# Software-pipelining the expert passes: the last normalisation of a pass now runs inside the next pass, across all engines

A Trainium2 kernel in raw Bass, reviewed for correctness before it was run.

## The reference

~~~python
import jax, jax.numpy as jnp
from jax import lax
import numpy as np
D_MODEL = 1024
BATCH = 1
SEQ = 512
DEPTH = 1
RWKV_HEADS = 8
RWKV_HEAD_DIM = 64
RWKV_WIDTH = RWKV_HEADS * RWKV_HEAD_DIM
DECAY_LORA = 32
ICLR_LORA = 32
VRES_LORA = 32
GATE_LORA = 96
SGU_GROUPS = 4
SGU_WIDTH = 256
SGU_CHUNK = 128
CONV_WIDTH = 256
CONV_KERNEL = 31
N_BRANCHES = 3
OFF_R = 0
OFF_K = OFF_R + RWKV_WIDTH
OFF_V = OFF_K + RWKV_WIDTH
OFF_WL = OFF_V + RWKV_WIDTH
OFF_AL = OFF_WL + DECAY_LORA
OFF_GL = OFF_AL + ICLR_LORA
RWKV_COLS = OFF_GL + GATE_LORA
OFF_SGU = RWKV_COLS
OFF_CONV = OFF_SGU + 2 * SGU_WIDTH
OFF_GATE = OFF_CONV + 2 * CONV_WIDTH
IN_COLS = OFF_GATE + N_BRANCHES * D_MODEL
OFF_VRES = IN_COLS
N_EXPERTS = 32
N_GROUPS = 4
EXPERTS_PER_GROUP = N_EXPERTS // N_GROUPS
TOP_K = 2
D_EXPERT = 512
EXPERT_BLOCK = 256
ALPHA = (2 * DEPTH) ** 0.25
BETA = (8 * DEPTH) ** -0.25
LN_EPS = 1e-5
GN_EPS = 64e-5
kernel_name = 'hybrid_rwkv7_sgu_conformer_grouped_moe'
def layer_norm(x, g, b):
    xf = x.astype(jnp.float32)
    mu = jnp.mean(xf, axis=-1, keepdims=True)
    var = jnp.mean(jnp.square(xf - mu), axis=-1, keepdims=True)
    return ((xf - mu) * lax.rsqrt(var + LN_EPS)).astype(x.dtype) * g + b
def token_shift_mix(p, mu):
    prev = jnp.pad(p, ((0, 0), (1, 0), (0, 0)))[:, :-1]
    return p + (prev - p) * mu
def wkv7_scan(r, decay, k, v, a, b):
    bsz, _, h, n = r.shape
    def step(state, inp):
        r_t, w_t, k_t, v_t, a_t, b_t = inp
        sa = jnp.einsum('bhvk,bhk->bhv', state, a_t)
        state = (state * w_t[:, :, None, :] + sa[..., None] * b_t[:, :, None, :]
                 + v_t[..., None] * k_t[:, :, None, :])
        return state, jnp.einsum('bhvk,bhk->bhv', state, r_t)
    xs = tuple(jnp.moveaxis(t, 1, 0) for t in (r, decay, k, v, a, b))
    _, y = lax.scan(step, jnp.zeros((bsz, h, n, n), jnp.float32), xs)
    return jnp.moveaxis(y, 0, 1)
def rwkv7_branch(r, k, v, wl, al, gl, w0, w_up, a0, a_up, g_up, k_k, k_a, r_k, gn_g, gn_b, w_o):
    f32 = jnp.float32
    bsz, seq, _ = r.shape
    def heads(t):
        return t.astype(f32).reshape(bsz, seq, RWKV_HEADS, RWKV_HEAD_DIM)
    w_log = -jax.nn.softplus(-(w0 + jnp.tanh(wl) @ w_up)) - 0.5
    decay = jnp.exp(-jnp.exp(heads(w_log)))
    iclr = jax.nn.sigmoid(a0 + al @ a_up)
    gate = jax.nn.sigmoid(gl) @ g_up
    kk = heads(k * k_k)
    kk = kk / jnp.maximum(jnp.sqrt(jnp.sum(kk * kk, axis=-1, keepdims=True)), 1e-12)
    kh = heads(k * (1 + (iclr - 1) * k_a))
    rh, vh, ah = heads(r), heads(v), heads(iclr)
    y = wkv7_scan(rh, decay, kh, vh, -kk, kk * ah)
    mu = jnp.mean(y, axis=-1, keepdims=True)
    var = jnp.mean(jnp.square(y - mu), axis=-1, keepdims=True)
    hn = (RWKV_HEADS, RWKV_HEAD_DIM)
    yn = (y - mu) * lax.rsqrt(var + GN_EPS) * gn_g.astype(f32).reshape(hn) + gn_b.astype(f32).reshape(hn)
    bonus = jnp.sum(rh * kh * r_k.astype(f32), axis=-1, keepdims=True) * vh
    out = (yn + bonus).reshape(bsz, seq, RWKV_WIDTH).astype(r.dtype) * gate
    return out @ w_o
def sgu_branch(pb, ln_g, ln_b, w_s, b_s, w_o):
    z = jax.nn.gelu(pb, approximate=False)
    u, v = z[..., :SGU_WIDTH], z[..., SGU_WIDTH:]
    v = layer_norm(v, ln_g, ln_b)
    bsz, seq, _ = v.shape
    vg = v.reshape(bsz, seq // SGU_CHUNK, SGU_CHUNK, SGU_GROUPS, SGU_WIDTH // SGU_GROUPS)
    causal = jnp.tril(jnp.ones((SGU_CHUNK, SGU_CHUNK), dtype=bool))
    w_c = jnp.where(causal, w_s, 0)
    mixed = jnp.einsum('gpq,bcqgd->bcpgd', w_c, vg) + jnp.transpose(b_s)[:, :, None]
    return (u * mixed.reshape(bsz, seq, SGU_WIDTH)) @ w_o
def conv_branch(pc, dw_kernel, dw_bias, ln_g, ln_b, w_o):
    h = pc[..., :CONV_WIDTH] * jax.nn.sigmoid(pc[..., CONV_WIDTH:])
    h = lax.conv_general_dilated(
        h, dw_kernel[:, None, :], window_strides=(1,), padding=[(CONV_KERNEL - 1, 0)],
        dimension_numbers=('NWC', 'WIO', 'NWC'), feature_group_count=CONV_WIDTH) + dw_bias
    h = jax.nn.silu(layer_norm(h, ln_g, ln_b))
    return h @ w_o
def grouped_moe(x, router_w, router_b, w_gate, w_up, w_down):
    bsz, seq, d = x.shape
    t = bsz * seq
    xf = x.reshape(t, d)
    scores = jax.nn.sigmoid((xf @ router_w).astype(jnp.float32))
    sel = (scores + router_b.astype(jnp.float32)).reshape(t, N_GROUPS, EXPERTS_PER_GROUP)
    group_score = jnp.sum(lax.top_k(sel, TOP_K)[0], axis=-1)
    grp = jnp.argmax(group_score, axis=-1)
    sel_in = jnp.take_along_axis(sel, grp[:, None, None], axis=1)[:, 0]
    _, local = lax.top_k(sel_in, TOP_K)
    expert = grp[:, None] * EXPERTS_PER_GROUP + local
    gate = jnp.take_along_axis(scores, expert, axis=1)
    gate = gate / jnp.sum(gate, axis=-1, keepdims=True)
    tk = t * TOP_K
    flat_e = expert.reshape(tk)
    flat_tok = jnp.repeat(jnp.arange(t, dtype=jnp.int32), TOP_K)
    flat_g = gate.reshape(tk)
    order = jnp.argsort(flat_e)
    e_sorted = flat_e[order]
    counts = jnp.bincount(flat_e, length=N_EXPERTS)
    padded = (counts + EXPERT_BLOCK - 1) // EXPERT_BLOCK * EXPERT_BLOCK
    pad_end = jnp.cumsum(padded)
    pad_start = pad_end - padded
    start = jnp.cumsum(counts) - counts
    dest = pad_start[e_sorted] + jnp.arange(tk, dtype=jnp.int32) - start[e_sorted]
    n_blocks = (tk + EXPERT_BLOCK - 1) // EXPERT_BLOCK + N_EXPERTS
    rows = n_blocks * EXPERT_BLOCK
    buf_tok = jnp.full((rows,), t, jnp.int32).at[dest].set(flat_tok[order])
    buf_gate = jnp.zeros((rows,), jnp.float32).at[dest].set(flat_g[order])
    block_expert = jnp.clip(
        jnp.searchsorted(pad_end, jnp.arange(n_blocks, dtype=jnp.int32) * EXPERT_BLOCK, side='right'),
        0, N_EXPERTS - 1)
    xb = jnp.take(xf, buf_tok, axis=0, mode='fill', fill_value=0).reshape(n_blocks, EXPERT_BLOCK, d)
    def expert_block(args):
        xblk, e = args
        h = jax.nn.silu(xblk @ w_gate[e]) * (xblk @ w_up[e])
        return h @ w_down[e]
    yb = lax.map(expert_block, (xb, block_expert)).reshape(rows, d)
    y = jnp.zeros((t, d), yb.dtype).at[buf_tok].add(yb * buf_gate[:, None].astype(yb.dtype), mode='drop')
    return y.reshape(bsz, seq, d)
def setup_inputs(seed: int = 0) -> dict:
    key = jax.random.key(seed)
    ks = iter(jax.random.split(key, 48))
    def nrm(shape, scale):
        return jax.random.normal(next(ks), shape, jnp.float32) * scale
    def uni(shape, lo, hi):
        return jax.random.uniform(next(ks), shape, jnp.float32, lo, hi)
    d, L = D_MODEL, DEPTH
    return {
        'x': nrm((BATCH, SEQ, d), 1.0),
        'w_in_first': nrm((d, IN_COLS), d ** -0.5),
        'w_in_rest': nrm((L - 1, d, IN_COLS + VRES_LORA), d ** -0.5),
        'rwkv_mu': uni((L, RWKV_COLS), 0.0, 1.0),
        'rwkv_mu_vres': uni((L - 1, VRES_LORA), 0.0, 1.0),
        'rwkv_w0': uni((L, RWKV_WIDTH), -5.0, 0.0),
        'rwkv_w_up': nrm((L, DECAY_LORA, RWKV_WIDTH), 0.5 * DECAY_LORA ** -0.5),
        'rwkv_a0': nrm((L, RWKV_WIDTH), 0.5),
        'rwkv_a_up': nrm((L, ICLR_LORA, RWKV_WIDTH), 0.5 * ICLR_LORA ** -0.5),
        'rwkv_g_up': nrm((L, GATE_LORA, RWKV_WIDTH), GATE_LORA ** -0.5),
        'rwkv_v0': nrm((L - 1, RWKV_WIDTH), 0.5),
        'rwkv_v_up': nrm((L - 1, VRES_LORA, RWKV_WIDTH), 0.5 * VRES_LORA ** -0.5),
        'rwkv_k_k': 0.85 + nrm((L, RWKV_WIDTH), 0.1),
        'rwkv_k_a': 1.0 + nrm((L, RWKV_WIDTH), 0.1),
        'rwkv_r_k': nrm((L, RWKV_HEADS, RWKV_HEAD_DIM), 0.1),
        'rwkv_gn_g': 1.0 + nrm((L, RWKV_WIDTH), 0.1),
        'rwkv_gn_b': nrm((L, RWKV_WIDTH), 0.01),
        'rwkv_w_o': nrm((L, RWKV_WIDTH, d), BETA * RWKV_WIDTH ** -0.5),
        'sgu_ln_g': 1.0 + nrm((L, SGU_WIDTH), 0.1),
        'sgu_ln_b': nrm((L, SGU_WIDTH), 0.01),
        'sgu_w': nrm((L, SGU_GROUPS, SGU_CHUNK, SGU_CHUNK), SGU_CHUNK ** -0.5),
        'sgu_b': 1.0 + nrm((L, SGU_GROUPS, SGU_CHUNK), 0.1),
        'sgu_w_o': nrm((L, SGU_WIDTH, d), BETA * SGU_WIDTH ** -0.5),
        'conv_dw': nrm((L, CONV_KERNEL, CONV_WIDTH), CONV_KERNEL ** -0.5),
        'conv_db': nrm((L, CONV_WIDTH), 0.01),
        'conv_ln_g': 1.0 + nrm((L, CONV_WIDTH), 0.1),
        'conv_ln_b': nrm((L, CONV_WIDTH), 0.01),
        'conv_w_o': nrm((L, CONV_WIDTH, d), BETA * CONV_WIDTH ** -0.5),
        'w_out': nrm((L, d, d), BETA * d ** -0.5),
        'ln1_g': 1.0 + nrm((L, d), 0.1),
        'ln1_b': nrm((L, d), 0.01),
        'router_w': nrm((d, N_EXPERTS), d ** -0.5),
        'router_b': nrm((N_EXPERTS,), 0.01),
        'moe_w_gate': nrm((L, N_EXPERTS, d, D_EXPERT), d ** -0.5),
        'moe_w_up': nrm((L, N_EXPERTS, d, D_EXPERT), d ** -0.5),
        'moe_w_down': nrm((L, N_EXPERTS, D_EXPERT, d), BETA * D_EXPERT ** -0.5),
        'ln2_g': 1.0 + nrm((L, d), 0.1),
        'ln2_b': nrm((L, d), 0.01),
    }
def reference(x, w_in_first, w_in_rest, rwkv_mu, rwkv_mu_vres, rwkv_w0, rwkv_w_up, rwkv_a0, rwkv_a_up,
              rwkv_g_up, rwkv_v0, rwkv_v_up, rwkv_k_k, rwkv_k_a, rwkv_r_k, rwkv_gn_g, rwkv_gn_b, rwkv_w_o,
              sgu_ln_g, sgu_ln_b, sgu_w, sgu_b, sgu_w_o, conv_dw, conv_db, conv_ln_g, conv_ln_b, conv_w_o,
              w_out, ln1_g, ln1_b, router_w, router_b, moe_w_gate, moe_w_up, moe_w_down, ln2_g, ln2_b):
    v_first = None
    for l in range(DEPTH):
        w_in = w_in_first if l == 0 else w_in_rest[l - 1]
        proj = x @ w_in
        pa = token_shift_mix(proj[..., :RWKV_COLS], rwkv_mu[l])
        r = pa[..., OFF_R:OFF_K]
        k = pa[..., OFF_K:OFF_V]
        v = pa[..., OFF_V:OFF_WL]
        wl = pa[..., OFF_WL:OFF_AL]
        al = pa[..., OFF_AL:OFF_GL]
        gl = pa[..., OFF_GL:RWKV_COLS]
        if l == 0:
            v_first = v
        else:
            vl = token_shift_mix(proj[..., OFF_VRES:], rwkv_mu_vres[l - 1])
            v = v + (v_first - v) * jax.nn.sigmoid(rwkv_v0[l - 1] + vl @ rwkv_v_up[l - 1])
        o_a = rwkv7_branch(r, k, v, wl, al, gl, rwkv_w0[l], rwkv_w_up[l], rwkv_a0[l], rwkv_a_up[l],
                           rwkv_g_up[l], rwkv_k_k[l], rwkv_k_a[l], rwkv_r_k[l], rwkv_gn_g[l], rwkv_gn_b[l],
                           rwkv_w_o[l])
        o_b = sgu_branch(proj[..., OFF_SGU:OFF_CONV], sgu_ln_g[l], sgu_ln_b[l], sgu_w[l], sgu_b[l], sgu_w_o[l])
        o_c = conv_branch(proj[..., OFF_CONV:OFF_GATE], conv_dw[l], conv_db[l], conv_ln_g[l], conv_ln_b[l],
                          conv_w_o[l])
        gates = jax.nn.sigmoid(proj[..., OFF_GATE:IN_COLS])
        merged = (gates[..., :D_MODEL] * o_a + gates[..., D_MODEL:2 * D_MODEL] * o_b
                  + gates[..., 2 * D_MODEL:] * o_c)
        x = layer_norm(ALPHA * x + merged @ w_out[l], ln1_g[l], ln1_b[l])
        moe_out = grouped_moe(x, router_w, router_b, moe_w_gate[l], moe_w_up[l], moe_w_down[l])
        x = layer_norm(ALPHA * x + moe_out, ln2_g[l], ln2_b[l])
    return x
_drawn_inputs = setup_inputs
def setup_inputs(seed=0):
    import zlib
    import numpy as np
    out = dict(_drawn_inputs(seed))
    spreads = {}
    factors = {'rwkv_w_up': 6.498,
     'rwkv_k_k': 3.744,
     'rwkv_gn_g': 2.758,
     'rwkv_gn_b': 24.944,
     'sgu_ln_g': 2.783,
     'sgu_ln_b': 22.682,
     'sgu_b': 2.94,
     'conv_db': 11.387,
     'conv_ln_b': 24.618,
     'ln2_b': 5.462,
     'conv_ln_g': 2.712}
    for name, (base, spread) in spreads.items():
        noise = np.random.default_rng([zlib.crc32(name.encode()), seed]).standard_normal(out[name].shape)
        drawn = base * np.exp(spread * noise) if base else spread * noise
        out[name] = __import__('jax').numpy.asarray(drawn.astype(out[name].dtype))
    for name, factor in factors.items():
        out[name] = (out[name] * factor).astype(out[name].dtype)
    return out
~~~

## The kernel before

This version passed the check below.

Parts that the change does not touch are left out, as marked.

~~~python
from contextlib import ExitStack
import numpy as np
import concourse.bass as bass
from concourse import mybir
F32 = mybir.dt.float32
I32 = mybir.dt.int32
U32 = mybir.dt.uint32
ALU = mybir.AluOpType
ACT = mybir.ActivationFunctionType
AX_X = mybir.AxisListType.X
ADD, SUB, MUL, MAX = ALU.add, ALU.subtract, ALU.mult, ALU.max
P = 128
T, D = 512, 1024
KT = D // P
TT = T // P
HD = 64
RW = 512
HP = RW // P
LORA_W, LORA_A, LORA_G = 32, 32, 96
SGU = 256
CONV, TAPS = 256, 31
OFF_WL = 3 * RW
OFF_GL = OFF_WL + LORA_W + LORA_A
OFF_SGU = OFF_GL + LORA_G
OFF_CONV = OFF_SGU + 2 * SGU
OFF_GATE = OFF_CONV + 2 * CONV
ALPHA = 2 ** 0.25
LN_EPS, GN_EPS = 1e-5, 64e-5
DECAY_SCALE = float(np.exp(-0.5))
N_EXP, GROUPS, TOPK, FE = 32, 4, 2, 512
PER_GROUP = N_EXP // GROUPS
SLOTS = 64
MORE = T * TOPK // SLOTS - 1
PASSES = N_EXP + MORE + 1
GU = KT * 2 * FE
WD = FE // P * D
CHUNK = 2 * 2 * FE
NCH = (GU + WD) // CHUNK
BIG = 1e30
MU, W0, A0, KK_, KA_, RK_, GNG, GNB, CDB, CLG, CLB, CDW = 0, 14, 18, 22, 26, 30, 34, 38, 42, 44, 46, 48
N_PAR = CDW + 2 * TAPS
CONSTS = {}
# ... lines 43 to 72 left out
TABLE = constant_table()
FILL = {"prep": 13, "turned": 2, "scores": 5, "solve": 1, "chain": 1, "y": 3, "var": 0}
EARLY_FILL = {"v_norm": 8, "conv_sum": 8, "conv_sq": 4, "conv_norm": 12}
CHUNKS = T // HD
GATE_TILES, EARLY = 3 * D // P, 4
PAIR_GATES = (GATE_TILES - EARLY) // HP
# ... lines 79 to 92 left out
TILES = column_tiles()
RING = 4
V_TILES = (4, 5)
# ... lines 96 to 113 left out
def program(nc, x_tok, xT, w_in, par, table, lora, rows, sgu_b, sgu_wT, w_o, w_out, router_w, zeros, w_gu, w_down, out):
    with ExitStack() as ctx:
        def sb(name, shape, dt=F32):
            return ctx.enter_context(nc.sbuf_tensor(name, shape, dt))
        def sem(name):
            return ctx.enter_context(nc.semaphore(name))
# ... lines 120 to 130 left out
        ARENA = 23100
# ... lines 132 to 134 left out
        proj = ctx.enter_context(nc.psum_tensor("proj", [P, 2, T], F32))
        bank = ctx.enter_context(nc.psum_tensor("bank", [P, 6, T], F32))
# ... lines 137 to 141 left out
        CLG_S, GNG_S, EPS_CONV, EPS_GN, MU_LATE = N_PAR, N_PAR + 2, N_PAR + 6, N_PAR + 7, N_PAR + 8
        WL, HALF = (slice(0, LORA_W + LORA_A), slice(P // 2, P // 2 + LORA_W + LORA_A)), T // 2
# ... lines 144 to 154 left out
        PADDED = T + TAPS - 1
# ... lines 156 to 177 left out
        KS, VS = (slice(0, HD), slice(HD, P)), (slice(HD, P), slice(0, HD))
# ... lines 179 to 181 left out
        V, AK = (per_chunk(HD) for _ in range(2))
        BR, KR = (per_chunk(P) for _ in range(2))
        L16, L16T, LX, ZT = (per_chunk(HD) for _ in range(4))
        E, ET = (arena[:, at:at + T].rearrange("p (h j n) -> p h j n", h=2, j=TT) for at in (8 * T, 10 * T))
# ... lines 186 to 199 left out
        SETS = 4
# ... lines 201 to 249 left out
        x1_dram = nc.dram_tensor("x1_rows", (T * 2, D // 2), F32).ap()
        y_dram = nc.dram_tensor("y_rows", (T * 2, D // 2), F32).ap()
# ... lines 252 to 295 left out
        s_xeTp, s_xeT, s_hp, s_silu, s_h, s_hTp, s_hT, s_yp, s_ye, s_yst, s_ylow = map(
            sem, ["xeT_psum", "xeT_out", "h_psum", "silu_ready", "h_ready", "hT_psum", "hT_out", "ye_psum", "ye_ready",
                  "lower_rows_stored", "lower_rows_in"])
        s_stat, s_pair, s_dev, s_root, s_x2 = map(sem, ["half_stats", "pair_stats_psum", "deviation_in", "deviation", "x2_ready"])
        s_base, s_sum, s_gains = sem("lower_rows_summed"), sem("rows_summed"), sem("gains_in_psum")
        s_norm2, s_y0 = sem("last_norm_steps"), sem("lower_rows_zeroed")
        block = ctx.enter_context(nc.Block())
# ... lines 303 to 375 left out
        def _(pool):
# ... lines 377 to 422 left out
            def gather(p):
                pool.tensor_copy(idx_now[:, 0:1], idx_tab[:, bass.ds(p, 1)]).then_inc(s_idx, 1)
                pool.wait_ge(s_idx, p + 1)
                pool.sem_inc(s_begun, 1)
                pool.indirect_dma_start(xe, None, x1_dram, bass.IndirectOffsetOnAxis(ap=idx_now[:, 0:1], axis=0),
                                        bounds_check=last_half_row, oob_is_err=False).then_inc(s_xe, 16)
            def next_tokens(p):
                pool.wait_ge(s_xe, p * 16 + 16)
                pool.wait_ge(s_xeTp, p + 1)
                pool.wait_ge(s_xnow, p + 1)
                gather(p + 1)
            def lower_rows(p, first=False):
                pool.tensor_copy(up_now[:, 0:1], up_tab[:, bass.ds(p, 1)]).then_inc(s_up, 1)
                pool.wait_ge(s_up, p + 1)
                if not first:
                    pool.wait_ge(s_yst, p * 16)
                pool.sem_inc(s_begun, 1)
                pool.indirect_dma_start(y_low, None, y_dram, bass.IndirectOffsetOnAxis(ap=up_now[:, 0:1], axis=0),
                                        bounds_check=last_half_row, oob_is_err=False).then_inc(s_ylow, 16)
            def scatter_lower(p):
                pool.tensor_copy(low_now[:, 0:1], low_tab[:, bass.ds(p, 1)]).then_inc(s_low, 1)
                pool.wait_ge(s_low, p + 1)
                pool.wait_ge(s_ye, p + 2)
                pool.sem_inc(s_begun, 1)
                pool.indirect_dma_start(y_dram, bass.IndirectOffsetOnAxis(ap=low_now[:, 0:1], axis=0), y_e, None,
                                        bounds_check=last_half_row, oob_is_err=False).then_inc(s_yst, 16)
            def scatter_out(p, first=False):
                if not first:
                    pool.wait_ge(s_ost, p * 16)
                pool.tensor_copy(out_now[:, 0:1], up_tab[:, bass.ds(p, 1)]).then_inc(s_outidx, 1)
                pool.wait_ge(s_outidx, p + 1)
                pool.wait_ge(s_x2, p + 1)
                pool.sem_inc(s_begun, 1)
                pool.indirect_dma_start(out_dram, bass.IndirectOffsetOnAxis(ap=out_now[:, 0:1], axis=0), x2, None,
                                        bounds_check=last_half_row, oob_is_err=False).then_inc(s_ost, 16)
            def one_pass(p, first=False):
                next_tokens(p + 1)
                scatter_lower(p)
                scatter_out(p, first)
                pool.wait_ge(s_ylow, p * 16 + 16)
                lower_rows(p + 1)
            gather(0)
            pool.wait_ge(s_more, 1)
            pool.memset(y_low, 0.0).then_inc(s_xe0, 1)
            next_tokens(0)
            pool.wait_ge(s_xe0, 2)
            pool.wait_ge(s_y0, 16 * (T // SLOTS))
            lower_rows(0, first=True)
            one_pass(0, first=True)
            with pool.Fori(1, N_EXP - 1) as i:
                one_pass(i)
            more = pool.value_load(more_i[0:1, 0:1], min_val=0, max_val=MORE)
            with pool.If(more > 0):
                with pool.Fori(0, more) as i:
                    one_pass(i + (N_EXP - 1))
            scatter_out(more + (N_EXP - 1))
            pool.wait_ge(s_ost, more * 16 + 16 * N_EXP)
            pool.wait_ge(s_yst, more * 16 + 16 * (N_EXP - 1))
            pool.wait_ge(s_ylow, more * 16 + 16 * N_EXP)
            pool.wait_ge(s_xe, more * 16 + 16 * (N_EXP + 1))
        @block.scalar
        def _(act):
            act.dma_start(par_sb[:, 0:N_PAR], par).then_inc(s_par, 16)
            act.dma_start(par_sb[WL[1], MU_LATE:MU_LATE + 2], par[WL[0], MU + 12:MU + 14]).then_inc(s_par, 16)
            state_ = {"phase": 0, "raw": 0, "seq": 0}
# ... lines 488 to 527 left out
            act.wait_ge(s_vstat, 1)
            act.activation(sgu_rs, sgu_rs, ACT.Sqrt).then_inc(s_vroot, 1)
            evac_gates(EARLY_FILL["v_norm"])
            act.wait_ge(s_lora, 2)
# ... lines 532 to 539 left out
            act.wait_ge(s_convvar, 1)
            act.activation(conv_rs, bank[:, 1, :], ACT.Sqrt, bias=par_col(EPS_CONV)).then_inc(s_convroot, 1)
            for i in range(2):
                act.wait_ge(s_convn, i + 1)
                act.wait_ge(s_scaled, 1)
                act.activation(conv_out[:, i, :], conv_sq[:, i, :], ACT.Silu, bias=par_col(CLB + i),
                               scale=par_col(CLG_S + i)).then_inc(s_convout, 1)
            evac_gates(EARLY_FILL["conv_norm"])
            act.wait_ge(s_early, 1)
            for hp in range(HP):
                take_raw()
                take_raw()
                act.wait_ge(s_z, hp + 1)
                act.activation(decay.rearrange("p (i t) -> p i t", i=2), bank[:, 0:2, 0:HALF], ACT.Sigmoid, bias=par_col(W0 + hp)).then_inc(s_decay, 1)
                act.activation(iclr.rearrange("p (i t) -> p i t", i=2), bank[:, 4:6, 0:HALF], ACT.Sigmoid, bias=par_col(A0 + hp)).then_inc(s_iclr, 1)
                act.wait_ge(s_cumlog, hp + 1)
                act.activation(cum, inv, ACT.Exp, scale=-DECAY_SCALE)
                act.activation(inv, inv, ACT.Exp, scale=DECAY_SCALE).then_inc(s_cum, 1)
                take_raw()
                act.wait_ge(s_ss, hp + 1)
                act.activation(norm, bank[:, 2, :], ACT.Sqrt).then_inc(s_norm, 1)
                evac_gates(FILL["prep"])
                act.wait_ge(s_tr, 4 * hp + 1)
# ... lines 563 to 588 left out
                for n in (8, 9):
                    evac_gates(FILL["solve"])
                out(10, (lambda g: Y1[:, g], 0))
                evac_gates(FILL["chain"] * (CHUNKS - 1))
                act.wait_ge(s_ymm, hp + 1)
                act.activation(ysq, bank[:, 3, :], ACT.Square).then_inc(s_yc, 1)
                evac_gates(FILL["y"])
                act.wait_ge(s_var, hp + 1)
                act.activation(yrs, bank[:, 1, :], ACT.Sqrt, bias=par_col(EPS_GN)).then_inc(s_yroot, 1)
                evac_gates(FILL["var"])
            for c in range(TT + 1):
                if c < TT:
                    act.wait_ge(s_lnvar, c + 1)
                    act.activation(ln_rs[:, c:c + 1], ln_rs[:, c:c + 1], ACT.Sqrt).then_inc(s_lnroot, 1)
                if c:
                    act.wait_ge(s_x1Tp, c)
                    b = 2 * ((c - 1) % 2)
                    act.activation(x1T[:, (c - 1) % 2, :, :], bank[:, b:b + 2, :].rearrange("p b (k t) -> p (b k) t", k=4), ACT.Copy).then_inc(s_x1T, 1)
                    act.dma_start(x1_dram.rearrange("(t h) d -> t (h d)", h=2)[(c - 1) * P:c * P, :], x1[:, c - 1, :]).then_inc(s_x1st, 16)
            act.wait_ge(s_scp, 1)
            act.activation(scores[:, :, :], bank[:, 4, 0:TT * N_EXP].rearrange("p (c e) -> p c e", c=TT), ACT.Sigmoid).then_inc(s_score, 1)
            def keep_rows(p, n):
                act.wait_ge(s_xe, p * 16 + 16)
                act.activation(x_now[n], xe, ACT.Copy, scale=ALPHA).then_inc(s_xnow, 1)
            def one_pass(p, n, first=False):
                act.activation(warm[:, 1:2], warm[:, 0:1], ACT.Silu)
                act.wait_ge(s_hp, p + 1)
                act.activation(h_e, bank[:, 0, 0:FE // 2], ACT.Silu).then_inc(s_silu, 1)
                act.wait_ge(s_base, p + (2 if n is None else 1))
                keep_rows(p + 1, 0 if n is None else 1 - n)
                if first:
                    act.wait_ge(s_gains, 1)
                else:
                    act.wait_ge(s_yst, p * 16)
                    act.wait_ge(s_sum, p)
                act.wait_ge(s_yp, p + 2)
                act.activation(y_e, bank[:, 1, :], ACT.Copy, scale=gate_tab[:, bass.ds(p, 1)]).then_inc(s_ye, 1)
                act.activation(warm[:, 2:3], warm[:, 0:1], ACT.Sqrt)
                act.wait_ge(s_dev, p + 1)
                act.activation(half_rs[:, 2:3], pair[:, 1:2], ACT.Sqrt, bias=half_rs[:, 1:2], scale=0.5).then_inc(s_root, 1)
            act.wait_ge(s_more, 1)
            act.sem_inc(s_ye, 1)
            keep_rows(0, 0)
            one_pass(0, 0, first=True)
            one_pass(1, 1)
            with act.Fori(1, N_EXP // 2) as i:
                for n in range(2):
                    one_pass(act.snap(i * 2 + n, min_val=2, max_val=N_EXP - 1), n)
            more = act.value_load(more_i[0:1, 0:1], min_val=0, max_val=MORE)
            with act.If(more > 0):
                with act.Fori(0, more) as i:
                    one_pass(i + N_EXP, None)
        @block.vector
        def _(dve):
            seq = {"n": 0, "raw": 0}
            def then(ins):
                seq["n"] += 1
                ins.then_inc(s_dve, 1)
                dve.wait_ge(s_dve, seq["n"])
            dve.wait_ge(s_par, 32)
            dve.tensor_scalar(par_sb[:, CLG_S:CLG_S + 2], par_sb[:, CLG:CLG + 2], CONV ** 0.5, None, MUL)
            dve.memset(par_sb[:, EPS_CONV:EPS_CONV + 1], CONV * LN_EPS)
            dve.memset(par_sb[:, EPS_GN:EPS_GN + 1], HD * GN_EPS)
            dve.tensor_scalar(par_sb[:, GNG_S:GNG_S + 4], par_sb[:, GNG:GNG + 4], HD ** 0.5, None, MUL).then_inc(s_scaled, 1)
            dve.wait_ge(s_scaled, 1)
            dve.wait_ge(s_projfree, 4)
            dve.wait_ge(s_pads, 2)
            for i in range(2):
                dve.tensor_tensor(conv_in[:, i, TAPS - 1:PADDED], conv_val[:, i, :], conv_gate[:, i, :], MUL).then_inc(s_convin, 1)
            dve.wait_ge(s_convin, 2)
            for tap in range(TAPS):
                for i in range(2):
                    src, w = conv_in[:, i, tap:tap + T], par_col(CDW + TAPS * i + tap)
                    if tap >= 1:
                        dve.wait_ge(s_convacc, 2 * tap + i - 1)
                    if tap == 0:
                        ins = dve.tensor_scalar(conv_acc[:, i, :], src, w, par_col(CDB + i), MUL, ADD)
                    else:
                        ins = dve.scalar_tensor_tensor(conv_acc[:, i, :], src, w, conv_acc[:, i, :], MUL, ADD)
                    ins.then_inc(s_convacc, 1)
            def shift(dst, mu, rows_=P, done=None):
                n = seq["raw"]
                seq["raw"] += 1
# ... lines 672 to 682 left out
            then(ins)
            dve.tensor_scalar(sgu_rs, sgu_mv[:, :, 1], LN_EPS, None, ADD).then_inc(s_vstat, 1)
            dve.wait_ge(s_vroot, 1)
            then(dve.reciprocal(sgu_rs, sgu_rs))
# ... lines 687 to 729 left out
            for hp in range(HP):
                shift(r_, 0 + hp)
                shift(k_, 4 + hp)
                dve.wait_ge(s_rawfree, 2 + 3 * hp + 2)
                then(dve.tensor_scalar(kk, k_, par_col(KK_ + hp), None, MUL))
                dve.tensor_tensor(sq, kk, kk, MUL).then_inc(s_sq, 1)
                dve.wait_ge(s_decay, hp + 1)
# ... lines 737 to 742 left out
                dve.wait_ge(s_norm, hp + 1)
                then(dve.tensor_scalar(norm, norm, 1e-12, None, MAX))
                then(dve.reciprocal(norm, norm))
                dve.wait_ge(s_cum, hp + 1)
# ... lines 747 to 831 left out
            for c in range(TT):
# ... lines 833 to 841 left out
                then(dve.bn_aggr(ln_mv[:, c, :], ln_stat[:, c, :]))
                dve.tensor_scalar(ln_rs[:, c:c + 1], ln_mv[:, c, 1:2], LN_EPS, None, ADD).then_inc(s_lnvar, 1)
                dve.wait_ge(s_lnroot, c + 1)
                then(dve.reciprocal(ln_rs[:, c:c + 1], ln_rs[:, c:c + 1]))
# ... lines 846 to 849 left out
                dve.tensor_tensor(x1[:, c, :], x1[:, c, :], ln_rows[:, 1, :], ADD).then_inc(s_x1, 1)
            def bc(name, shape, n=None):
                v = C(name) if n is None else C(name)[:, 0:n]
                return v.unsqueeze(1).broadcast_to([P, shape, n or CONSTS[name][1]])
            NG = TT * GROUPS
            dve.memset(warm, 0.0)
            dve.memset(chosen[:, 0, :], 0.0)
            dve.wait_ge(s_score, 1)
# ... lines 858 to 873 left out
            GATE_, RANK, QUOT, BASE, PASS_, LEFT, TMP, ROW = range(2, 10)
# ... lines 875 to 885 left out
            KC = TOPK * TT
# ... lines 887 to 912 left out
            EXTRA, INCL, FIRST, ZERO = range(4)
            NM = T // SLOTS - 1
# ... lines 915 to 940 left out
            dve.tensor_copy(gate_tab[:, :], tab[:, 2, :])
            dve.tensor_scalar(half_rs[:, 0:1], C("half"), 4.0 * T, None, ADD)
            dve.tensor_scalar(idx_tab[:, :], tab[:, 0, :], C("half"), 4.0 * T, ADD, ADD).then_inc(s_tab, 1)
            dve.tensor_scalar(up_tab[:, :], tab[:, 1, :], C("half"), 4.0 * T, ADD, ADD)
            lower = chosen[:, :, :].rearrange("p c e -> p (c e)")[:, 0:PASSES]
            then(dve.tensor_copy(lower, tab[:, 1, :]))
            then(dve.tensor_tensor(lower, tab[:, 0, :], lower, SUB))
            then(dve.tensor_scalar(low_tab[:, :], lower, half_rs[:, 0:1], None, ADD))
            dve.tensor_copy(more_i[:, :], count[:, INCL, N_EXP - 1:N_EXP]).then_inc(s_more, 1)
            dve.wait_ge(s_more, 1)
            def products(p):
                dve.wait_ge(s_hp, p + 1)
                dve.wait_ge(s_silu, p + 1)
                dve.tensor_tensor(h_e, h_e, bank[:, 0, FE // 2:FE], MUL).then_inc(s_h, 1)
                turned(p + 1)
                dve.wait_ge(s_hTp, p + 1)
                dve.tensor_copy(hT, bank[:, 3, 0:FE // 2].rearrange("p (c s) -> p c s", c=2)).then_inc(s_hT, 1)
            half_mv = ln_mv[:, 0, :]
            mean, dev_in, root = half_rs[:, 0:1], half_rs[:, 1:2], half_rs[:, 2:3]
            def finish(p, n, first=False):
                dve.wait_ge(s_xnow, p + 1)
                dve.wait_ge(s_ylow, p * 16 + 16)
                if not first:
                    dve.wait_ge(s_ost, p * 16)
                dve.tensor_tensor(x2, x_now[n], y_low, ADD).then_inc(s_base, 1)
                dve.wait_ge(s_base, p + 2)
                dve.wait_ge(s_ye, p + 2)
                dve.tensor_tensor(x2, x2, y_e, ADD).then_inc(s_sum, 1)
                dve.wait_ge(s_sum, p + 1)
                dve.bn_stats(ln_stat[:, 0, 0:6], x2).then_inc(s_norm2, 1)
                dve.wait_ge(s_norm2, p * 4 + 1)
                dve.memset(half_rs[:, 3:4], 0.0)
                dve.bn_aggr(half_mv, ln_stat[:, 0, 0:6]).then_inc(s_stat, 1)
                dve.wait_ge(s_pair, p + 2)
                dve.tensor_scalar(mean, pair[:, 0:1], 0.5, None, MUL)
                dve.scalar_tensor_tensor(dev_in, pair[:, 0:1], -0.5, half_mv[:, 0:1], MUL, ADD).then_inc(s_norm2, 1)
                dve.wait_ge(s_norm2, p * 4 + 2)
                dve.tensor_scalar(dev_in, dev_in, dev_in, LN_EPS, MUL, ADD).then_inc(s_dev, 1)
                dve.scalar_tensor_tensor(x2, x2, mean, ln2_g, SUB, MUL).then_inc(s_norm2, 1)
                dve.wait_ge(s_root, p + 1)
                dve.reciprocal(root, root).then_inc(s_norm2, 1)
                dve.wait_ge(s_norm2, p * 4 + 4)
                dve.scalar_tensor_tensor(x2, x2, root, ln2_b, MUL, ADD).then_inc(s_x2, 1)
            def turned(p):
                dve.wait_ge(s_xeTp, p + 1)
                dve.tensor_copy(xeT, bank[:, 2, :].rearrange("p (c s) -> p c s", c=4)).then_inc(s_xeT, 1)
            turned(0)
            dve.sem_inc(s_base, 1)
            dve.sem_inc(s_stat, 1)
            products(0)
            dve.wait_ge(s_lnback, 64)
            dve.tensor_copy(ln2_g, y_e)
            dve.tensor_copy(ln2_b, x2).then_inc(s_gains, 1)
            dve.wait_ge(s_gains, 1)
            finish(0, 0, first=True)
            products(1)
            finish(1, 1)
            with dve.Fori(1, N_EXP // 2) as i:
                for n in range(2):
                    p = dve.snap(i * 2 + n, min_val=2, max_val=N_EXP - 1)
                    products(p)
                    finish(p, n)
            more = dve.value_load(more_i[0:1, 0:1], min_val=0, max_val=MORE)
            with dve.If(more > 0):
                with dve.Fori(0, more) as i:
                    products(i + N_EXP)
                    finish(i + N_EXP, 0)
        @block.tensor
        def _(pe):
            st = {"phase": 0, "tile": 0}
            def open_phase():
                ph = st["phase"]
                st["phase"] += 1
                if ph >= 2:
                    pe.wait_ge(s_projfree, ph - 1)
                return ph % 2
            def tile_in():
                n = st["tile"]
                st["tile"] += 1
                pe.wait_ge(s_win[n % RING], 16 * (n // RING + (n % RING >= 2)))
                return n % RING
            def channels(w=P):
                slot, b = tile_in(), open_phase()
                for k in range(KT):
                    ins = pe.matmul(proj[0:w, b, :], ring[:, slot, k, 0:w], xT_sb[:, k, :], start=(k == 0), stop=(k == KT - 1))
                ins.then_inc(s_proj, 1)
            for k in range(KT):
                if k % 2 == 0:
                    pe.wait_ge(s_x[k // 2], 48)
                for b in range(2):
                    ins = pe.matmul(proj[:, b, :], ring[:, b, k, :], xT_sb[:, k, :], start=(k == 0), stop=(k == KT - 1))
                    if k == KT - 1:
# ... lines 1033 to 1073 left out
            for i in range(2):
                for c in range(TT):
                    for at in range(2):
                        g = 2 * i + at
                        ins = pe.matmul(bank[HD * at:HD * at + HD, 2 + i, c * P:(c + 1) * P], sgu_v[:, c, g * HD:(g + 1) * HD],
                                        sgu_w[:, g, :], start=True, stop=True)
            ins.then_inc(s_mix, 1)
            fill(EARLY_FILL["conv_sq"])
# ... lines 1082 to 1086 left out
            for hp in range(HP):
# ... lines 1088 to 1097 left out
                for at, half in enumerate(WL):
                    for b, up in enumerate((slice(half.start, half.start + LORA_W), slice(half.start + LORA_W, half.stop))):
                        ins = pe.matmul(bank[:, 4 * b + at, 0:HALF], lora_sb[up, 0, ch], wl_al[up, 0:HALF], start=True, stop=True)
                ins.then_inc(s_z, 1)
                channels()
                pe.wait_ge(s_sq, hp + 1)
                pe.matmul(bank[:, 2, :], C("head_ones"), sq, start=True, stop=True).then_inc(s_ss, 1)
                pe.wait_ge(s_pr, hp + 1)
                pe.matmul(bank[:, 3, :], C("head_ones"), kkn, start=True, stop=True).then_inc(s_bs, 1)
                fill(FILL["prep"])
                pe.wait_ge(s_ch, hp + 1)
                for b, src in ((2, ar[:, 0, :]), (5, v_), (3, bH), (4, kH)):
                    for j in range(TT):
                        part = src[:, j * P:(j + 1) * P]
                        if b == 5:
                            ins = pe.matmul(bank[:, b, j * P:(j + 1) * P], part, C("centre"), start=True, stop=True)
                        else:
                            ins = pe.transpose(bank[:, b, j * P:(j + 1) * P], part, C("ident"))
# ... lines 1116 to 1120 left out
                for j in range(TT):
                    for banks, lhs in (((0, 1), bT), ((2, 5), kT)):
                        for h, c in quarters:
                            t = slice(j * P + HD * c, j * P + HD * c + HD)
                            pe.matmul(bank[HD * c:HD * c + HD, banks[h], j * P:(j + 1) * P], lhs[KS[h], t],
                                      ar[KS[h], 0:2 + h:1 + h, t], start=True, stop=True)
                    for h, c in quarters:
                        t = slice(j * P + HD * c, j * P + HD * c + HD)
                        ins = pe.matmul(bank[HD * c:HD * c + HD, 3 + h, j * P:j * P + HD], ar[KS[h], 0, t], bT[KS[h], t], start=True, stop=True)
                ins.then_inc(s_sc, 1)
                fill(FILL["scores"])
                def stage(acts, dves, products, more=0):
                    for g in range(2):
                        if acts:
# ... lines 1135 to 1137 left out
                        for b, lhsT, rhs in products(g):
                            n = rhs.shape[-1]
                            for j in range(TT):
                                for t in KS:
                                    ins = pe.matmul(bank[t, 3 * g + b, j * n:j * n + n], lhsT[t, j, :], rhs[t, j, :], start=True, stop=True)
                        ins.then_inc(s_dm, 1)
                    fill(more)
                more = FILL["solve"]
                pe.wait_ge(s_scev, 3 * hp + 1)
                stage(0, 0, lambda g: [(0, L16T[:, g], L16[:, g]), (1, L16[:, g], L16T[:, g])])
                pe.wait_ge(s_scev, 3 * hp + 3)
                stage(1, 1, lambda g: [(0, ET[:, g], E[:, g]), (2, E[:, g], ZT[:, g])])
                for g in range(2):
                    pe.wait_ge(s_da, 16 * hp + 2 + g + 1)
                    pe.wait_ge(s_dd, 14 * hp + 2 + g + 1)
                    for j in range(TT):
                        for c in range(2):
                            t = slice(HD * c, HD * c + HD)
                            pe.matmul(bank[t, 3 * g + 1, j * HD:j * HD + HD], AK[t, g, j, :], V[t, g, j, :], start=True, stop=True)
                    for j in range(TT):
                        for t in KS:
                            ins = pe.matmul(bank[t, 3 * g + 2, j * HD:j * HD + HD], L16[t, g, j, :], ZT[t, g, j, :], start=True, stop=True)
                    ins.then_inc(s_dm, 1)
                fill(more)
                stage(3, 3, lambda g: [(0, L16[:, g], ZT[:, g])], more)
                stage(4, 0, lambda g: [(2, L16[:, g], E[:, g])], more)
                stage(0, 4, lambda g: [(2, LX[:, g], ZT[:, g]), (1, ZT[:, g], LX[:, g])])
                stage(0, 0, lambda g: [(0, ZT[:, g], X0[:, g])])
                stage(5, 5, lambda g: [(1, ET[:, g], E[:, g])], more)
                stage(7, 0, lambda g: [(2, L16T[:, g], L16[:, g])], more)
                stage(6, 6, lambda g: [(0, L16[:, g], Y0[:, g])])
                for g in range(2):
                    pe.wait_ge(s_da, 16 * hp + 14 + g + 1)
                    for j in range(TT):
                        at, t = slice(j * P, (j + 1) * P), [slice(HD * c, HD * c + HD) for c in range(2)]
                        for part in (KS[g], VS[g]):
                            for c in range(2):
                                pe.matmul(bank[part, 3 * g + 1 + c, at], Y1[t[c], g, j, part], BR[t[c], g, j, :], start=True, stop=part == KS[g])
                        for c in range(2):
                            ins = pe.matmul(bank[VS[g], 3 * g + 1 + c, at], V[t[c], g, j, :], KR[t[c], g, j, :], start=False, stop=True)
                    ins.then_inc(s_dm, 1)
                pe.wait_ge(s_init, 4 * hp + 4)
                for c in range(CHUNKS - 1):
                    for h in range(2):
# ... lines 1182 to 1185 left out
                        pe.matmul(bank[KS[h], 0, HD * (c % 2):HD * (c % 2) + HD], gh[:, h, c // 2, HD * (c % 2):HD * (c % 2) + HD],
                                  state[:, c, h, :], start=True, stop=True).then_inc(s_cm, 1)
                    fill(FILL["chain"])
                pe.wait_ge(s_ce, 2 * (CHUNKS - 1) * (hp + 1))
                pe.wait_ge(s_out2, 2 * hp + 2)
                for c in range(CHUNKS):
                    for h in range(2):
                        ins = pe.matmul(bank[HD * h:HD * h + HD, 3, HD * c:HD * c + HD], state[:, c, h, :],
                                        out2[:, h, c // 2, HD * (c % 2):HD * (c % 2) + HD], start=True, stop=True)
                ins.then_inc(s_ymm, 1)
                pe.matmul(bank[:, 5, :], lora_sb[0:LORA_G, 1, ch], gl[0:LORA_G, :], start=True, stop=True)
                fill(FILL["y"])
                pe.wait_ge(s_yc, hp + 1)
                pe.matmul(bank[:, 1, :], C("head_ones"), ysq, start=True, stop=True).then_inc(s_var, 1)
                fill(FILL["var"])
            for m in range(KT):
# ... lines 1202 to 1206 left out
                for n, src, k0, nk in parts:
                    if m == 0 and n == 0:
                        pe.wait_ge(s_out, HP)
                    for k in range(nk):
# ... lines 1211 to 1251 left out
            for n in range(TT + 1, 1, -1):
                pe.matmul(bank[:, 5, (TT + 1 - n) * N_EXP:(TT + 1) * N_EXP], C("ones"), chosen[:, 0:n, :], start=(n == TT + 1), stop=False)
            pe.matmul(bank[:, 5, 0:TT * N_EXP], C("earlier"), chosen[:, 1:, :], start=False, stop=True).then_inc(s_rank, 1)
            for n in range(TOPK * TT):
                if n % 2 == 0:
                    pe.wait_ge(s_hot, n // 2 + 1)
                if n == 0:
                    pe.wait_ge(s_score, 1)
                ins = pe.matmul(bank[:, 4, 0:3 * PASSES], slot_hot[:, n, :], pass_hot[:, n, :, :], start=(n == 0), stop=(n == TOPK * TT - 1))
            ins.then_inc(s_tabp, 1)
            pe.wait_ge(s_tab, 1)
            def turn(p):
                pe.wait_ge(s_xe, p * 16 + 16)
                pe.wait_ge(s_xeT, p)
                for c in range(4):
                    ins = pe.transpose(bank[:, 2, c * P:(c + 1) * P], xe[:, c * P:(c + 1) * P], C("ident"))
                ins.then_inc(s_xeTp, 1)
            def pair_stats(p):
                pe.wait_ge(s_stat, p + 1)
                for h in range(2):
                    ins = pe.matmul(pair[SLOTS * h:SLOTS * h + SLOTS, :], C("ident_twice"), ln_mv[:, 0, :], start=True, stop=True)
                ins.then_inc(s_pair, 1)
            def one_pass(p, b, loads, last):
                pe.wait_ge(s_xeT, p + 1)
                gu = [v.rearrange("p (k h n) -> p k h n", k=2, h=2) for v in w_chunk[b][0:4]]
                for k in range(KT):
                    if k == 4:
                        pair_stats(p)
                    if k % 2 == 0:
                        pe.wait_ge(s_w[b][k // 2], loads)
                    for h in range(2):
                        ins = pe.matmul(bank[SLOTS * h:SLOTS * h + SLOTS, 0, :], xeT[:, k % 4, SLOTS * (k // 4):SLOTS * (k // 4) + SLOTS],
                                        gu[k // 2][:, k % 2, h, :], start=(k == 0), stop=(k == KT - 1))
                    if k == KT - 1:
                        ins.then_inc(s_hp, 1)
                    elif k % 2 == 1 and last:
                        ins.then_inc(s_used, 1)
                turn(p + 1)
                pe.wait_ge(s_h, p + 1)
                for c in range(2):
                    ins = pe.transpose(bank[:, 3, c * P:(c + 1) * P], h_e[:, c * P:(c + 1) * P], C("ident"))
                ins.then_inc(s_hTp, 1)
                if last:
                    pe.sem_inc(s_used, 1)
                pe.wait_ge(s_hT, p + 1)
                pe.wait_ge(s_ye, p + 1)
                wd = [v.rearrange("p (f h n) -> p f h n", f=2, h=2) for v in w_chunk[b][4:6]]
                for f in range(4):
                    if f % 2 == 0:
                        pe.wait_ge(s_w[b][4 + f // 2], loads)
                    for h in range(2):
                        ins = pe.matmul(bank[SLOTS * h:SLOTS * h + SLOTS, 1, :], hT[:, f % 2, SLOTS * (f // 2):SLOTS * (f // 2) + SLOTS],
                                        wd[f // 2][:, f % 2, h, :], start=(f == 0), stop=(f == 3))
                    if f == 1 and last:
                        ins.then_inc(s_used, 1)
                ins.then_inc(s_yp, 1)
            turn(0)
            pe.wait_ge(s_first, 1)
            pe.sem_inc(s_yp, 1)
            def expert(e, b, loads):
                extra = pe.value_load(extra_i[0:1, bass.ds(e, 1)], min_val=0, max_val=MORE)
                first = pe.value_load(first_i[0:1, bass.ds(e, 1)], min_val=0, max_val=PASSES - 2)
                pe.wait_ge(s_yp, first + 1)
                pe.sem_inc(s_used, 1)
                with pe.If(extra > 0):
                    with pe.Fori(0, extra) as n:
                        one_pass(first + n, b, loads, False)
                one_pass(first + extra, b, loads, True)
            with pe.Fori(0, N_EXP // SETS) as i:
                for b in range(SETS):
                    expert(pe.snap(i * SETS + b, min_val=0, max_val=N_EXP - 1), b, i * 16 + 16)
            pe.wait_ge(s_more, 1)
            more = pe.value_load(more_i[0:1, 0:1], min_val=0, max_val=MORE)
            pair_stats(more + N_EXP)
def tiles_of(v):
    return v.reshape(-1, P).T
def kernel(**inputs):
# ... lines 1329 to 1345 left out
    arrays = {
# ... lines 1347 to 1351 left out
        "lora": lora,
        "rows": np.concatenate([a[n].reshape(-1) for n in ("sgu_ln_g", "sgu_ln_b", "ln1_g", "ln1_b", "ln2_g", "ln2_b", "router_b")])[None],
        "sgu_b": a["sgu_b"][0],
        "sgu_wT": a["sgu_w"][0].transpose(2, 0, 1),
# ... lines 1356 to 1362 left out
    }
    nc = bacc.Bacc("TRN2", target_bir_lowering=False, num_devices=1)
    aps = []
    for name, v in arrays.items():
        arrays[name] = v = np.ascontiguousarray(v)
        aps.append(nc.dram_tensor(name, v.shape, mybir.dt.from_np(v.dtype), kind="ExternalInput").ap())
    out = nc.dram_tensor("out", (T, D), F32, kind="ExternalOutput").ap()
# ... lines 1370 to 1373 left out
~~~

## The change

The final layer norm of each expert pass sat on the critical path between VectorE, TensorE and ScalarE. The change splits `finish` into a first part that ends with `bn_aggr` and a second part, `normed`, which VectorE runs after the next pass's `products`. The matching ScalarE root (`deviation`) and the TensorE half-row combination (`pair_stats`) move along with it. GpSimd fetches the next pass's lower rows before it stores the finished rows, so that fetch no longer waits for the norm.

~~~diff
--- before.py
+++ after.py
@@ -457,11 +457,12 @@
                                         bounds_check=last_half_row, oob_is_err=False).then_inc(s_ost, 16)
             def one_pass(p, first=False):
                 next_tokens(p + 1)
                 scatter_lower(p)
+                pool.wait_ge(s_ylow, p * 16 + 16)
+                pool.wait_ge(s_base, p + 2)
+                lower_rows(p + 1)
                 scatter_out(p, first)
-                pool.wait_ge(s_ylow, p * 16 + 16)
-                lower_rows(p + 1)
             gather(0)
             pool.wait_ge(s_more, 1)
             pool.memset(y_low, 0.0).then_inc(s_xe0, 1)
             next_tokens(0)
@@ -609,24 +610,30 @@
             act.activation(scores[:, :, :], bank[:, 4, 0:TT * N_EXP].rearrange("p (c e) -> p c e", c=TT), ACT.Sigmoid).then_inc(s_score, 1)
             def keep_rows(p, n):
                 act.wait_ge(s_xe, p * 16 + 16)
                 act.activation(x_now[n], xe, ACT.Copy, scale=ALPHA).then_inc(s_xnow, 1)
+            def deviation(p, early=False):
+                if not early:
+                    act.activation(warm[:, 2:3], warm[:, 0:1], ACT.Sqrt)
+                act.wait_ge(s_dev, p + 1)
+                act.activation(half_rs[:, 2:3], pair[:, 1:2], ACT.Sqrt, bias=half_rs[:, 1:2], scale=0.5).then_inc(s_root, 1)
             def one_pass(p, n, first=False):
                 act.activation(warm[:, 1:2], warm[:, 0:1], ACT.Silu)
                 act.wait_ge(s_hp, p + 1)
                 act.activation(h_e, bank[:, 0, 0:FE // 2], ACT.Silu).then_inc(s_silu, 1)
+                if n is None:
+                    deviation(p - 1, early=True)
                 act.wait_ge(s_base, p + (2 if n is None else 1))
                 keep_rows(p + 1, 0 if n is None else 1 - n)
                 if first:
                     act.wait_ge(s_gains, 1)
                 else:
                     act.wait_ge(s_yst, p * 16)
                     act.wait_ge(s_sum, p)
+                if not first and n is not None:
+                    deviation(p - 1)
                 act.wait_ge(s_yp, p + 2)
                 act.activation(y_e, bank[:, 1, :], ACT.Copy, scale=gate_tab[:, bass.ds(p, 1)]).then_inc(s_ye, 1)
-                act.activation(warm[:, 2:3], warm[:, 0:1], ACT.Sqrt)
-                act.wait_ge(s_dev, p + 1)
-                act.activation(half_rs[:, 2:3], pair[:, 1:2], ACT.Sqrt, bias=half_rs[:, 1:2], scale=0.5).then_inc(s_root, 1)
             act.wait_ge(s_more, 1)
             act.sem_inc(s_ye, 1)
             keep_rows(0, 0)
             one_pass(0, 0, first=True)
@@ -637,8 +644,9 @@
             more = act.value_load(more_i[0:1, 0:1], min_val=0, max_val=MORE)
             with act.If(more > 0):
                 with act.Fori(0, more) as i:
                     one_pass(i + N_EXP, None)
+            deviation(more + (N_EXP - 1))
         @block.vector
         def _(dve):
             seq = {"n": 0, "raw": 0}
             def then(ins):
@@ -970,8 +978,9 @@
                 dve.bn_stats(ln_stat[:, 0, 0:6], x2).then_inc(s_norm2, 1)
                 dve.wait_ge(s_norm2, p * 4 + 1)
                 dve.memset(half_rs[:, 3:4], 0.0)
                 dve.bn_aggr(half_mv, ln_stat[:, 0, 0:6]).then_inc(s_stat, 1)
+            def normed(p):
                 dve.wait_ge(s_pair, p + 2)
                 dve.tensor_scalar(mean, pair[:, 0:1], 0.5, None, MUL)
                 dve.scalar_tensor_tensor(dev_in, pair[:, 0:1], -0.5, half_mv[:, 0:1], MUL, ADD).then_inc(s_norm2, 1)
                 dve.wait_ge(s_norm2, p * 4 + 2)
@@ -993,19 +1002,23 @@
             dve.tensor_copy(ln2_b, x2).then_inc(s_gains, 1)
             dve.wait_ge(s_gains, 1)
             finish(0, 0, first=True)
             products(1)
+            normed(0)
             finish(1, 1)
             with dve.Fori(1, N_EXP // 2) as i:
                 for n in range(2):
                     p = dve.snap(i * 2 + n, min_val=2, max_val=N_EXP - 1)
                     products(p)
+                    normed(p - 1)
                     finish(p, n)
             more = dve.value_load(more_i[0:1, 0:1], min_val=0, max_val=MORE)
             with dve.If(more > 0):
                 with dve.Fori(0, more) as i:
                     products(i + N_EXP)
+                    normed(i + (N_EXP - 1))
                     finish(i + N_EXP, 0)
+            normed(more + (N_EXP - 1))
         @block.tensor
         def _(pe):
             st = {"phase": 0, "tile": 0}
             def open_phase():
@@ -1274,10 +1287,8 @@
             def one_pass(p, b, loads, last):
                 pe.wait_ge(s_xeT, p + 1)
                 gu = [v.rearrange("p (k h n) -> p k h n", k=2, h=2) for v in w_chunk[b][0:4]]
                 for k in range(KT):
-                    if k == 4:
-                        pair_stats(p)
                     if k % 2 == 0:
                         pe.wait_ge(s_w[b][k // 2], loads)
                     for h in range(2):
                         ins = pe.matmul(bank[SLOTS * h:SLOTS * h + SLOTS, 0, :], xeT[:, k % 4, SLOTS * (k // 4):SLOTS * (k // 4) + SLOTS],
@@ -1286,8 +1297,9 @@
                         ins.then_inc(s_hp, 1)
                     elif k % 2 == 1 and last:
                         ins.then_inc(s_used, 1)
                 turn(p + 1)
+                pair_stats(p)
                 pe.wait_ge(s_h, p + 1)
                 for c in range(2):
                     ins = pe.transpose(bank[:, 3, c * P:(c + 1) * P], h_e[:, c * P:(c + 1) * P], C("ident"))
                 ins.then_inc(s_hTp, 1)
~~~

## The check

The check is the build for the chip, then a run in the instruction-level simulator with its race detector on. The run must end, and the outputs must be finite and agree with the reference within bounds. The ways it can end:

A. it passes
B. a data race: two accesses to the same memory (SBUF, PSUM or DRAM) that nothing orders, a PSUM bank conflict among them
C. a semaphore race: a wait that different increments can meet, or an increment or clear that is not ordered with a wait and can change what the wait sees
D. deadlock or hang: instructions wait on each other for ever, whether the build finds the cycle, the simulator stops, or the run times out
E. NaN or inf turns up in an output or on the way
F. wrong values: finite, but they differ from the reference by more than the check allows
G. a read of memory that was never written or still holds another tile's data, or an access out of bounds
H. the build refuses the kernel: no space, an operand or instruction that the hardware rules do not allow, or a check of the builder such as low-precision accumulation
I. the chip stops the program with an error

## The review, before the run

Let L = `more + 31` be the last pass. VectorE now runs `finish(p)`, `products(p+1)`, `normed(p)`, `finish(p+1)`.

**Deadlock, the first risk.**
- `normed(p)` needs `s_pair` ≥ p+2. That is `pair_stats(p+1)` in TensorE's pass p+1, which waits for `s_stat` ≥ p+2 (the seed plus `finish(0..p)`). VectorE has already done this.
- TensorE first runs `turn(p+2)`, which needs `gather(p+2)`. GpSimd issues it in `next_tokens(p+1)`, ahead of `scatter_out(p)`, the only step there that waits for `s_x2` ≥ p+1.
- `normed(p)` also needs `s_root` ≥ p+1 from `deviation(p)` in ScalarE's pass p+1. Before it ScalarE waits, in the fixed passes, for `s_hp` ≥ p+2, `s_base` ≥ p+2, `s_xe` of `gather(p+2)`, `s_yst` ≥ 16(p+1) and `s_sum` ≥ p+1. The first comes from TensorE's pass p+1, the others from `finish(p)` or from GpSimd steps ahead of `scatter_out(p)`.
- In the extra passes `keep_rows` waits for `s_base` ≥ p+2, which is `finish(p)`. That now sits behind `normed(p-1)`. `deviation(p - 1, early=True)` runs before this wait, so the cycle is broken.
- GpSimd's new `wait_ge(s_base, p + 2)` needs `finish(p)`, which needs `s_ost` ≥ 16p. `scatter_out(p-1)` of the previous GpSimd pass supplies it.

**Counts.**
- `s_norm2`: `finish(p)` brings 4p+1 and `normed(p)` brings 4p+2 to 4p+4, so every old wait value still fits.
- `deviation` runs for p−1 in passes 1..L and once more after the loops, L+1 times in all. `normed` does the same. At the switch, pass 31 does `deviation(30)` and pass 32 does `deviation(31)`.
- The closing `pair_stats(more + N_EXP)` brings `s_pair` to L+2, which `normed(L)` asks for.
- With `more` = 0 the tails use 31 and still match. GpSimd's final totals are unchanged.
- Each of these semaphores is raised by one engine in order. At most one DMA per semaphore is in flight.

**Buffers.**
- `y_low`: the earlier fetch is guarded by `s_base` ≥ p+2, after VectorE's read, and by `s_yst` ≥ 16(p+1) inside `lower_rows`.
- `x2`: it stays live through `products(p+1)`, which does not touch it. `finish(p+1)` overwrites it only after `s_ost` ≥ 16(p+1).
- `y_e`: ScalarE still waits for `s_yst` and `s_sum`.
- `ln_mv[:, 0, :]`: TensorE reads it before `s_pair`, and the next `bn_aggr` follows `normed`. The seeded `pair_stats(0)` now comes after `s_hp`, but still before `s_hTp`, which `products(0)` awaits before `finish(0)`.
- `half_rs`: the `dev_in` read is ordered by `s_dev`. The old `root` is consumed before the next `s_dev`.
- `up_now`, `out_now`, `low_now`: each is rewritten only after its earlier DMA's wait.
- `x_now`: the alternation in the fixed passes and the single buffer in the extra passes keep their `s_base` guards.
- `y_dram`: in the fixed passes, scatter and fetch of one pass were equally unordered before. They name different tokens' rows.

**PSUM, the least trusted place.** `pair` is declared in a part not shown, and it now lives across the transposes into bank 3 and the down product into bank 1.
- Banks 0, 1 and 2 are filled across all 512 columns. Bank 0 is impossible, because the old `pair_stats` ran mid-accumulation there. Bank 2 would already have raced with `turn(p+1)`.
- Bank 1 would now break, because the down product starts after `s_hT` while `normed` still reads `pair`. It is an unlikely home for a separate view.
- The free half of bank 3 would work. The transposes write columns 0–255 and finish before `s_hTp`. The next write to that bank waits for `s_stat`, after both reads. The Trainium skill's PSUM page says a starting matmul clears status bits, not data, so `pair` would survive.
- An otherwise unused bank is safe outright.
- VectorE's reads of `pair` end before `s_dev`, so ScalarE's read does not collide with them.

**Build and numerics.** `p - 1` on a register value is the only new expression form, and it is affine. No shape, dtype or arithmetic changes. `s_begun` keeps four increments per pass; any waiter is not shown. Omitting the warm-up in the early root is only a timing matter.

Chances: A 86%, B 5%, C 2%, D 3%, E 0.5%, F 1%, G 0.5%, H 1.5%, I 0.5%.

Forecast: A.

## The result

The version passed the check. It also gave the right result on a Trainium2 chip.

## An earlier try

An earlier version of this change deadlocked:

~~~text
DeadlockException: Deadlock detected!
simulate(): machine quiescent with 14 timeline(s) still parked — deadlock:
  core 0 I-2443: parked on SemWait { wait: SyncWait { sync_type: semaphore, id: 245, ant_name: Some("deviation"), wait_mode: sem_ge_reg, wait_value: None, wait_reg: Some("DVE_tmp_2440") }, receive_overhead_ns: 7 }
  core 0 I-2445: parked on DeviceAcquire { device: Engine { engine: DVE, component: WAIT_STAGE }, role: OTHER, parts: DeviceParts { mask: 65535, mode: 0 } }
  core 0 I-5617: parked on DeviceAcquire { device: Engine { engine: PE, component: WAIT_STAGE }, role: OTHER, parts: DeviceParts { mask: 65535, mode: 0 } }
  core 0 I-5617: parked on SemWait { wait: SyncWait { sync_type: semaphore, id: 242, ant_name: Some("half_stats"), wait_mode: sem_ge_reg, wait_value: None, wait_reg: Some("PE_tmp_5614") }, receive_overhead_ns: 29 }
  core 0 I-5618: parked on DeviceAcquire { device: Engine { engine: PE, component: WAIT_STAGE }, role: OTHER, parts: DeviceParts { mask: 65535, mode: 0 } }
  core 0 I-5623: parked on DeviceAcquire { device: Engine { engine: PE, component: WAIT_STAGE }, role: OTHER, parts: DeviceParts { mask: 65535, mode: 0 } }
[cut]
~~~

From that version to this one:

~~~diff
--- before.py
+++ after.py
@@ -605,34 +605,37 @@
                     act.wait_ge(s_x1Tp, c)
                     b = 2 * ((c - 1) % 2)
                     act.activation(x1T[:, (c - 1) % 2, :, :], bank[:, b:b + 2, :].rearrange("p b (k t) -> p (b k) t", k=4), ACT.Copy).then_inc(s_x1T, 1)
                     act.dma_start(x1_dram.rearrange("(t h) d -> t (h d)", h=2)[(c - 1) * P:c * P, :], x1[:, c - 1, :]).then_inc(s_x1st, 16)
             act.wait_ge(s_scp, 1)
             act.activation(scores[:, :, :], bank[:, 4, 0:TT * N_EXP].rearrange("p (c e) -> p c e", c=TT), ACT.Sigmoid).then_inc(s_score, 1)
             def keep_rows(p, n):
                 act.wait_ge(s_xe, p * 16 + 16)
                 act.activation(x_now[n], xe, ACT.Copy, scale=ALPHA).then_inc(s_xnow, 1)
-            def deviation(p):
-                act.activation(warm[:, 2:3], warm[:, 0:1], ACT.Sqrt)
+            def deviation(p, early=False):
+                if not early:
+                    act.activation(warm[:, 2:3], warm[:, 0:1], ACT.Sqrt)
                 act.wait_ge(s_dev, p + 1)
                 act.activation(half_rs[:, 2:3], pair[:, 1:2], ACT.Sqrt, bias=half_rs[:, 1:2], scale=0.5).then_inc(s_root, 1)
             def one_pass(p, n, first=False):
                 act.activation(warm[:, 1:2], warm[:, 0:1], ACT.Silu)
                 act.wait_ge(s_hp, p + 1)
                 act.activation(h_e, bank[:, 0, 0:FE // 2], ACT.Silu).then_inc(s_silu, 1)
+                if n is None:
+                    deviation(p - 1, early=True)
                 act.wait_ge(s_base, p + (2 if n is None else 1))
                 keep_rows(p + 1, 0 if n is None else 1 - n)
                 if first:
                     act.wait_ge(s_gains, 1)
                 else:
                     act.wait_ge(s_yst, p * 16)
                     act.wait_ge(s_sum, p)
-                if not first:
+                if not first and n is not None:
                     deviation(p - 1)
                 act.wait_ge(s_yp, p + 2)
                 act.activation(y_e, bank[:, 1, :], ACT.Copy, scale=gate_tab[:, bass.ds(p, 1)]).then_inc(s_ye, 1)
             act.wait_ge(s_more, 1)
             act.sem_inc(s_ye, 1)
             keep_rows(0, 0)
             one_pass(0, 0, first=True)
             one_pass(1, 1)
             with act.Fori(1, N_EXP // 2) as i:
~~~

## Which parts matter

Each of these was run through the same check:

- the change without its part at lines 461 to 463 (from `scatter_out(p, first)`) of the kernel before: passed the check
- the change without its part at lines 624 to 641 (from `act.wait_ge(s_yp, p + 2)`) of the kernel before: deadlocked ("DeadlockException: Deadlock detected! / simulate(): machine quiescent with 22 timeline(s) still parked — deadlock: /   core 0 I-1125: parked on SemWait { wait: SyncWait { sync_type: semaphore, id: 244, ant_name: Some("deviation_in"), wait_mode: sem_ge_imm, wait_value: Some(1), wait_reg: None }, receive_overhead_ns: 8 }")

## Why

The risk was a cycle between engines. VectorE now runs `products(p)`, `normed(p - 1)`, `finish(p)`, so every wait that ScalarE meets before `deviation(p - 1)` must be served by something ahead of `normed(p - 1)`.

**Fixed passes.** Before `deviation(p - 1)` ScalarE waits for:
- `s_hp` ≥ p+1 from TensorE's pass p, which needs `s_xeT` ≥ p+1 from `products(p - 1)`;
- `s_base` ≥ p+1 and `s_sum` ≥ p, both from `finish(p - 1)`;
- `s_xe` of `gather(p + 1)` and `s_yst` ≥ 16p, which GpSimd issues ahead of `scatter_out(p - 1)`.

None of these needs `normed(p - 1)`.

**Extra passes.** Here `act.wait_ge(s_base, p + (2 if n is None else 1))` asks for `s_base` ≥ p+2, which is `finish(p)`. That lies behind `normed(p - 1)`, which waits for `s_root` ≥ p. The earlier try put `deviation(p - 1)` after that wait, so ScalarE and VectorE each waited for the other. This version calls `deviation(p - 1, early=True)` first.

The message shows VectorE parked on "deviation" (`s_root`) and TensorE on "half_stats" (`s_stat`). The parked ScalarE line is not in the part printed. The two versions differ only where `n is None`, so the fault was in the extra passes, and the checked input has at least one.

The TensorE wait fits exactly one. VectorE stops in `normed(31)`, with `s_stat` at 1 + 32 = 33. `pair_stats(32)` needs 33 and goes through. With `more` = 1 the closing `pair_stats(more + N_EXP)` needs 34 and parks. With more extra passes, `turn(34)` would park first, on `s_xe`, because GpSimd stops in `scatter_out(31)` (`s_x2` ≥ 32), ahead of `gather(34)`, which would also wait for `keep_rows(33)`.

**The old tail must go.** With the part at lines 624 to 641 left out, ScalarE stopped on "deviation_in" with immediate value 1. That is `act.wait_ge(s_dev, p + 1)` at the end of pass 0. In code order, `normed(0)` raises `s_dev` after `products(1)`, and `products(1)` needs `s_silu` ≥ 2 from ScalarE's pass 1. ScalarE could not leave pass 0.

**GpSimd's order is free.** With the part at lines 461 to 463 left out the kernel still passed. In the old order `scatter_out(p)` waits for `s_x2`, which needs nothing from `lower_rows(p + 1)`. Moving the fetch forward is therefore for overlap, not for correctness.

In the new order `pool.wait_ge(s_base, p + 2)` keeps the fetch into `y_low` behind VectorE's read. Without it none of GpSimd's other waits before that fetch follows that read in a fixed pass; `s_yst`, for one, follows `y_e` and not that read. That would be a data race (by reading, not run).

**Another slip.** Lowering the extra passes' wait to `s_base` ≥ p+1 would also remove the cycle. It would let `keep_rows(p + 1)` overwrite `x_now[0]` while `finish(p)` may still read it (not run).

**Counts.** `s_norm2` still ends each pass at 4p+4. `deviation` and `normed` each run once per pass, the last time after the loops.

**Not settled.** The place of `pair` in PSUM is not shown; the pass only says that it caused no reported fault here. More than one trip of the extra loop, and an input with none, are argued by count alone (not run, as far as the messages tell).

## On a chip

A simulator pass alone leaves the chip's real timing between engines open. The Trainium skill's PSUM page says that two engines meeting in one bank and quadrant raise an error and can give wrong data. A right result on a Trainium2 chip is reported here, but nothing shown tells how many runs or which other inputs were tried.

## The review in hindsight

The review was right, and the deciding step was its fourth deadlock point: in the extra passes `keep_rows` waits for `s_base` ≥ p+2, "That now sits behind `normed(p-1)`", and the early call comes before this wait. That is the cycle on which the earlier try stopped, found by treating the fixed and the extra passes separately.

Its counts for `s_pair`, `s_stat` and the calls after the loops also hold. It justified GpSimd's new `s_base` wait by the read of `y_low`, and the run with the old order does not speak against this: the new order is not needed for the answer.

It gave least trust to the home of `pair` in PSUM, which the printed code does not show. It worked through the possible banks and said what each would imply. The pass does not tell which one is used. No real flaw appears in the reasoning that led to the forecast.

## What to carry to other kernels

When part of a pass is moved into the next one, list every wait that the partner engine meets before its half of the handshake, and check that none is served, directly or through a third engine, by code that lies behind the wait for that half. Do this separately for each loop variant: here the fixed passes tolerated a place that deadlocked the extra passes, because the single buffer there asks for a semaphore value one higher. Remove the old half from its former place and add the last call after the loops; leaving that part out, so that the old half stayed in its place, deadlocked in pass 0.
